# A change to a kernel

A Trainium2 kernel in raw Bass. Each change is traced through the code before it is run; then its result is given, and at the end why.

## The inputs

From the reference program:

~~~python
D_MODEL = 2048
BATCH = 1
SEQ = 256
DEPTH = 1
HEAD_DIM = 128
N_HEADS_DSA = 8
N_HEADS_MOBA = 8
KV_LATENT = 256
IDX_HEADS = 16
IDX_DIM = 64
DSA_TOPK_MAX = 256
MOBA_BLOCK = 256
MOBA_TOPK_MAX = 3
N_MEM = 256
N_HEADS_MEM = 4
D_FF = -(-8 * D_MODEL // (3 * 256)) * 256
ATTN_Q_BLOCK = 128
MOBA_Q_BLOCK = 64
DSA_WIDTH = N_HEADS_DSA * HEAD_DIM
MOBA_WIDTH = N_HEADS_MOBA * HEAD_DIM
MEM_WIDTH = N_HEADS_MEM * HEAD_DIM
SPLIT_SIZES = (DSA_WIDTH, KV_LATENT, IDX_HEADS * IDX_DIM, IDX_DIM, IDX_HEADS,
               MOBA_WIDTH, MOBA_WIDTH, MOBA_WIDTH, D_MODEL, D_MODEL)
IN_WIDTH = sum(SPLIT_SIZES)
ALPHA = (2.0 * DEPTH) ** 0.25
BETA = (8.0 * DEPTH) ** -0.25
LN_EPS = 1e-5
CHUNK = 64
Q_BLOCK = 128
N_HEADS = 4
BRANCH_W = N_HEADS * HEAD_DIM
N_BRANCH = 3
LEFT_CHUNKS = 8
BAND = (LEFT_CHUNKS + 1) * CHUNK
MAX_REL = 128
N_REL = 2 * MAX_REL + 1
QKVG_COLS = N_BRANCH * 4 * BRANCH_W
IN_COLS = QKVG_COLS + N_HEADS + N_BRANCH * D_MODEL
EPS = 1e-6
NEG = -1e30
def setup_inputs(seed=0):
    out = dict(first_inputs(seed))
    for name, value in second_inputs(seed + 1).items():
        if name != "x":
            out[name + "_2"] = value
    return out
def setup_inputs(seed=0):
    import zlib
    import numpy as np
    out = dict(_drawn_inputs(seed))
    spreads = {}
    factors = {'b_gate': 8.0,
     'kv_norm_g': 8.0,
     'idx_k_norm_g': 8.0,
     'idx_k_norm_b': 8.0,
     'norm_g_2': 7.067,
     'b_f_2': 64.0,
     'b_gate_2': 8.0,
     'qk_norm_g_2': 8.0}
    for name, (base, spread) in spreads.items():
        noise = np.random.default_rng([zlib.crc32(name.encode()), seed]).standard_normal(out[name].shape)
        drawn = base * np.exp(spread * noise) if base else spread * noise
        out[name] = __import__('jax').numpy.asarray(drawn.astype(out[name].dtype))
    for name, factor in factors.items():
        out[name] = (out[name] * factor).astype(out[name].dtype)
    return out
~~~

## The kernel

This version passes the check below. Parts that the changes do not touch are left out, as marked.

~~~python
from contextlib import ExitStack, contextmanager
import concourse.bass as bass
from concourse import mybir
F32 = mybir.dt.float32
F32R = mybir.dt.float32r
ACT = mybir.ActivationFunctionType
ALU = mybir.AluOpType
AX = mybir.AxisListType
ds = bass.ds
P = 128
S = 256
R = S // P
# ... lines 13 to 81 left out
    def next(self, name, n=1):
        self.local[name] = self.local.get(name, 0) + n
        return self.value(name)
# ... lines 85 to 112 left out
def two_blocks(nc, a, out, per):
    ctx = ExitStack()
    with ctx:
# ... lines 116 to 118 left out
        def sem(name):
            if name not in sems:
                sems[name] = ctx.enter_context(nc.semaphore("s_" + name))
            return sems[name]
# ... lines 123 to 195 left out
            ("oh", [P, H_DSA, S], F32R), ("ol", [P, H_DSA, S], F32R), ("gate_a", [P, R, D], F32))
        (_, _, v_dsa) = shared(
            ("pad1", [P, 2 * H_MOBA, S], F32), ("pad2", [P, R, H_MOBA * HD], F32),
            ("v_dsa", [P, R, H_DSA * HD], F32))
        (_, gate_b) = shared(("pad", [P, 3 * 8 * S], F32), ("gate_b", [P, R, D], F32))
        x_res = sb("x_res", [P, R, D])
        (mem_nat, mem_hl, kmem_t, vmem) = shared(
            ("mem_nat", [P, R, D], F32), ("mem_hl", [P, KT, 2, S], F32R),
            ("kmem_t", [P, H_MEM, S], F32), ("vmem", [P, R, H_MEM * HD], F32))
        (qmem_t, om_h, om_l) = shared(
            ("qmem_t", [P, H_MEM, S], F32), ("om_h", [P, H_MEM, S], F32R), ("om_l", [P, H_MEM, S], F32R))
        (ff_h, ff_l) = shared(("ff_h", [P, 4 * 4, S], F32R), ("ff_l", [P, 4 * 4, S], F32R))
        (_, more_stage, more_hi, more_lo) = shared(
            ("pad_more", [P, 32 * S], F32), ("more_stage", [P, MORE, GK, NB], F32),
            ("more_hi", [P, MORE, GK, NB], F32R), ("more_lo", [P, MORE, GK, NB], F32R))
        (q2_t, k2_t, v2, s2_t, y_h, y_l, gate2, merged2) = shared(
            ("q2_t", [P, H_B2, S], F32), ("k2_t", [P, H_B2, S], F32), ("v2", [P, R, BR_W], F32),
            ("s2_t", [P, H_B2, S], F32), ("y_h", [P, H_B2, S], F32R), ("y_l", [P, H_B2, S], F32R),
            ("gate2", [P, R, D], F32), ("merged2", [P, R, D], F32))
        lat_hi, lat_lo = oh[:, 0:2, :], ol[:, 0:2, :]
        mem_hi, mem_lo = mem_hl[:, :, 0, :], mem_hl[:, :, 1, :]
        x_in = gate_a
        ps = ctx.enter_context(nc.psum_tensor("b_ps", [P, 8, NB], F32))
        ACC, TP, SC, AUX, PT, OT = 0, 2, 4, 5, 6, 7
        MEM_SC, MEM_PT = (SC, AUX, PT, OT), (TP, TP + 1, SC, AUX)
        mem_exp = (logits[:, 0, :], logits[:, 1, :], nat[:, 0, :], nat[:, 1, :])
        mem_pt = (probs_t[:, :], aux_a[:, :], aux_b[:, :], silu_g[:, 0, :])
        mem_out = [ps[:, bank, 0:S] for bank in (PT, OT, TP, TP + 1)]
        def bank_of(t, normed):
            return (SC, PT)[t - 2] if normed and t in (2, 3) else TP + t % 2
        def columns(t):
            return [slice(2 * t + k - 4, 2 * t + k - 3) for k in range(2)]
        HEADS_IN = ((ACC, ACC + 1, SC, AUX), (TP, TP + 1, SC, AUX), (ACC, ACC + 1, PT, OT), (TP, TP + 1, SC, AUX),
                    (ACC, ACC + 1, PT, SC), (TP, TP + 1, ACC, ACC + 1), (PT, SC, TP, TP + 1), (ACC, ACC + 1, PT, SC))
        KEYS_MEM, QUERIES_MEM = (SC, AUX, PT, OT), (ACC, ACC + 1, SC, AUX)
        ext = nc.dram_tensor("rel_ext", [H_B2, 2 * S - 1], F32).ap()
        block = ctx.enter_context(nc.Block())
        def flat(x):
            return x.rearrange("p a n -> p (a n)")
        def width(g):
            return FIRST_W if isinstance(g, int) and 1 <= g // (KT // GK) < 2 else NB
        def landing(slot):
            return stage[:, slot] if slot < SLOTS else more_stage[:, slot - SLOTS]
        def upper(slot):
            return w_hi[:, slot] if slot < SLOTS else more_hi[:, slot - SLOTS]
        def rest(slot):
            return w_lo[:, slot] if slot < SLOTS else more_lo[:, slot - SLOTS]
        @block.sync
        def _(sp):
            c = Counts("sp", per)
            def group(w, row, col, n=NB):
                slot, ring = slot_of(c.local.get("g", 0) + c.base.get("g", 0))
                back = c.value("g", ring - 1)
                if some(back):
                    sp.wait_ge(sem("lo_done"), back)
                for at, width_, to in ((col, n, 0),) if n == NB else ((C_LAT, LAT, 0), (C_KIDX, KIDX_W, LAT)):
                    src = w[row:row + GK * P, ds(at, width_)].rearrange("(t p) n -> p t n", p=P)
                    sp.dma_start(landing(slot)[:, :, to:to + width_], src).then_inc(sem(f"landed{slot}"), 16)
                c.next("g")
            def blockw(w, row, col, kts=KT, n=NB):
                for j in range(kts // GK):
                    group(w, row + j * GK * P, col, n)
            def blocks(name, w, row, col, count, kts=KT):
                with c.loop(sp, name, count) as i:
                    blockw(w, row, col + i * NB, kts)
            def x_chunk(n):
                cols = slice(n * NB, (n + 1) * NB)
                sp.dma_start(x_in[:, :, cols], a["x"][:, cols].rearrange("(r p) n -> p r n", p=P))\
# ... lines 264 to 270 stand in the diff
            group(a["w_in"], 3 * GK * P, C_QIDX)
            x_chunk(2)
            x_chunk(3)
            for j in range(4, KT // GK):
                group(a["w_in"], j * GK * P, C_QIDX)
            blockw(a["w_in"], 0, C_LAT, n=FIRST_W)
            blockw(a["w_in"], 0, C_QIDX + NB)
            blocks("q_dsa", a["w_in"], 0, C_QDSA, 2)
            blocks("qk_m", a["w_in"], 0, C_QM, 4)
            for b in range(2):
                blockw(a["w_in"], 0, C_VM + b * NB)
            for b in range(H_DSA * HD // NB):
                slot = c.value("g") % SLOTS
                sp.wait_ge(sem("lo_done"), c.value("g", SLOTS - 1))
                src = a["w_uv"][b * 4 * LAT:(b + 1) * 4 * LAT, :].rearrange("(h t p) d -> t p h d", p=P, t=GK)
                for t in range(GK):
                    sp.dma_start(stage[:, slot, t, :].rearrange("p (h d) -> p h d", h=4), src[t])\
                      .then_inc(sem(f"landed{slot}"), 16)
                c.next("g")
            for gcol, wo in ((C_GA, a["w_o_dsa"]), (C_GB, a["w_o_moba"])):
                blocks(f"gate{gcol}", a["w_in"], 0, gcol, 4)
                blocks(f"up{gcol}", wo, 0, 0, 4, 8)
            blocks("w_out", a["w_out"], 0, 0, 4)
            blockw(a["w_kv_mem"], 0, 0)
            blockw(a["w_q_mem"], 0, 0)
            blockw(a["w_kv_mem"], 0, NB)
            for b in range(4):
                blockw(a["w_o_mem"], 0, b * NB, 4)
            for f0, nf in FFN_PARTS:
                with c.loop(sp, f"ffn_in{f0}", nf) as i:
                    blockw(a["w_ffn_in"], 0, (i + f0) * NB)
                    blockw(a["w_ffn_in"], 0, (i + f0) * NB + D_FF)
                if nf == 4:
                    blocks(f"ffn_out{f0}", a["w_ffn_out"], f0 * NB, 0, 4, 4 * nf)
                else:
                    for b in range(4):
                        blockw(a["w_ffn_out"], f0 * NB, b * NB, 4 * nf)
            for n in range(3):
                for b in range(4):
                    blockw(a["w_in_2"], 0, (4 * n + (0, 1, 3, 2)[b]) * BR_W)
                blocks(f"gate2_{n}", a["w_in_2"], 0, C_G2 + n * D, 4)
                with c.loop(sp, f"up2_{n}", 2) as i:
                    for b in range(2):
                        blockw(a["w_up_2"], n * BR_W, (i * 2 + b) * NB, 4)
            for b in range(4):
                blockw(a["w_out_2"], 0, b * NB)
            assert c.value("g") == N_GROUPS, (c.value("g"), N_GROUPS)
            for b in range(3):
                sp.wait_ge(sem("tile_out1"), c.at(f"final{b}"))
                sp.dma_start(out[:, b * NB:(b + 1) * NB].rearrange("(r p) n -> p r n", p=P),
                             x_res[:, :, b * NB:(b + 1) * NB]).then_inc(sem("out"), 16)
            for r in range(R):
                sp.wait_ge(sem(f"tile_out{r}"), c.at(f"last{r}"))
                sp.dma_start(out[r * P:(r + 1) * P, 3 * NB:], x_res[:, r, 3 * NB:]).then_inc(sem("out"), 16)
            sp.wait_ge(sem("out"), 16 * 5)
        @block.gpsimd
        def _(pool):
            c = Counts("pool", per)
            def load(dst, src, name, **how):
                pool.dma_start(dst, src, **how).then_inc(sem(name), 16)
            def rows(v):
                return v.partition_broadcast(P)
            pool.memset(ident[:, :], 0.0).then_inc(sem("pool_step"), 1)
            pool.wait_ge(sem("pool_step"), c.next("pool_step"))
            pool.affine_select(out=ident[:, :], in_=ident[:, :], compare_op=ALU.not_equal, fill=1.0,
                               base=0, pattern=[[-1, P]], channel_multiplier=1).then_inc(sem("ident"), 1)
            load(kv_g[:, :], rows(a["kv_norm_g"]), "small")
            load(ik_g[:, :], rows(a["idx_k_norm_g"]), "small")
            load(ik_b[:, :], rows(a["idx_k_norm_b"]), "small")
            pool.memset(ones[:, :], 1.0).then_inc(sem("pool_step"), 1)
            pool.wait_ge(sem("pool_step"), c.next("pool_step"))
            pool.memset(causal[:, :], 0.0).then_inc(sem("pool_step"), 1)
            pool.wait_ge(sem("pool_step"), c.next("pool_step"))
            pool.memset(strict_t[:, :], 0.0).then_inc(sem("pool_step"), 1)
            pool.wait_ge(sem("pool_step"), c.next("pool_step"))
            pool.memset(lower[:, :], 1.0).then_inc(sem("pool_step"), 1)
            pool.wait_ge(sem("pool_step"), c.next("pool_step"))
            pool.iota(bias_m[:, 0:P], pattern=[[1, P]], base=0, channel_multiplier=-1,
                      allow_small_or_imprecise_dtypes=True).then_inc(sem("pool_step"), 1)
            pool.wait_ge(sem("pool_step"), c.next("pool_step"))
            pool.iota(bias_m[:, P:CW], pattern=[[1, S]], base=-P, channel_multiplier=-1,
                      allow_small_or_imprecise_dtypes=True).then_inc(sem("pool_step"), 1)
            pool.wait_ge(sem("pool_step"), c.next("pool_step"))
            for t, (lo, hi) in enumerate(TILE_COLS):
                pool.affine_select(out=causal[:, lo:hi], in_=causal[:, lo:hi], compare_op=ALU.is_ge,
                                   fill=NEG, base=t * P, pattern=[[-1, hi - lo]], channel_multiplier=1)\
                    .then_inc(sem("pool_step"), 1)
                pool.wait_ge(sem("pool_step"), c.next("pool_step"))
                pool.affine_select(out=bias_m[:, lo:hi], in_=bias_m[:, lo:hi], compare_op=ALU.is_ge,
                                   fill=NEG, base=t * P, pattern=[[-1, hi - lo]], channel_multiplier=1)\
                    .then_inc(sem("pool_step"), 1)
                pool.wait_ge(sem("pool_step"), c.next("pool_step"))
            for t, (lo, hi) in enumerate(((0, S), (S, CW))):
                pool.affine_select(out=strict_t[:, lo:hi], in_=strict_t[:, lo:hi], compare_op=ALU.is_gt,
                                   fill=NEG, base=0, pattern=[[1, hi - lo]], channel_multiplier=-1)\
                    .then_inc(sem("pool_step"), 1)
                pool.wait_ge(sem("pool_step"), c.next("pool_step"))
            pool.affine_select(out=lower[:, :], in_=lower[:, :], compare_op=ALU.is_ge, fill=0.0,
                               base=0, pattern=[[-1, P]], channel_multiplier=1).then_inc(sem("pool_step"), 1)
            pool.wait_ge(sem("pool_step"), c.next("pool_step"))
# ... lines 371 to 375 left out
            for edge, at in ((row[:, 0:side], side), (row[:, side + 2 * MAX_REL + 1:], side + 2 * MAX_REL)):
                pool.tensor_copy(edge, row[:, at:at + 1].to_broadcast([H_B2, side])).then_inc(sem("pool_step"), 1)
                pool.wait_ge(sem("pool_step"), c.next("pool_step"))
# ... lines 379 to 433 left out
            pool.memset(upto[:, :, :], 1.0).then_inc(sem("pool_step"), 1)
            pool.wait_ge(sem("pool_step"), c.next("pool_step"))
            for t in range(R):
                pool.affine_select(out=upto[:, t, :], in_=upto[:, t, :], compare_op=ALU.is_ge, fill=0.0,
                                   base=-t * P, pattern=[[1, S]], channel_multiplier=-1).then_inc(sem("pool_step"), 1)
                pool.wait_ge(sem("pool_step"), c.next("pool_step"))
# ... lines 440 to 442 left out
            def centre_scale(n, r):
                x = x_res[:, r, n * NB:(n + 1) * NB]
                pool.tensor_scalar(x, x, mv[:, r, 0:1], rstd[:, r:r + 1], ALU.subtract, ALU.mult)\
                    .then_inc(sem("pool_step"), 1)
                c.next("pool_step")
            def weigh(n, r):
                cols = slice(n * NB, (n + 1) * NB)
                x = x_res[:, r, cols]
                pool.tensor_tensor(x, x, vec_a[:, cols], ALU.mult).then_inc(sem("pool_step"), 1)
                pool.wait_ge(sem("pool_step"), c.next("pool_step"))
                return pool.tensor_tensor(x, x, vec_b[:, cols], ALU.add)
            for m in range(3):
                if m == 0:
                    pool.wait_ge(sem("norm_ready"), 1)
                    for n in (2, 3):
                        for r in range(R):
                            centre_scale(n, r)
                        for r in range(R):
                            pool.wait_ge(sem("pool_step"), c.value("pool_step"))
# ... lines 462 to 464 left out
                else:
                    if m == 1:
                        for g in range(G_FFN, G_FFN + 2):
                            slot, _ = slot_of(g)
                            pool.wait_ge(sem("hi"), g + 1)
                            pool.wait_ge(sem("lo_done"), g)
                            pool.tensor_tensor(rest(slot), landing(slot), upper(slot).bitcast(F32), ALU.subtract)\
# ... lines 472 to 477 left out
                    third = c.value("pool_step")
# ... lines 479 to 482 left out
                    pool.wait_ge(sem("pool_step"), third)
# ... lines 484 to 507 left out
                pool.wait_ge(sem("tile_out1"), c.at(f"v2_{n}"))
                stage_heads(f"branch{n}", H_B2, q2_t if n < 2 else k2_t, v2)
                if n < 2:
                    pool.wait_ge(sem("tile_out1"), c.at(f"gates2_{n}"))
                    load(vec_a[:, :], rows(a["b_gate_2"][0, (n + 1) * D:(n + 2) * D]), "vec")
                if n == 0:
                    pool.wait_ge(sem("s_read"), c.at("forget"))
                    pool.wait_ge(sem("tile_out1"), c.at("ups0") + 4)
                    for h in range(H_B2):
                        for lo, hi in TILE_COLS:
                            src = bass.AP(tensor=ext.tensor, offset=ext.offset + h * (2 * S - 1) + P,
                                          ap=[[1, P], [1, hi - lo]])
                            load(bias4[:, h, lo:hi], src, "rel")
                            pool.wait_ge(sem("rel"), c.next("rel", 16))
                else:
                    merge(f"merge{n}", merged2, gate2, c.at(f"ups{n}"))
                    c.mark(f"summed_b{n}", "summed")
        @block.tensor
        def _(pe):
            c = Counts("pe", per)
            mm, T = nc.tensor.matmul, nc.tensor.transpose
            def group(kt, first, last, hi, lo, n=NB):
                slot, _ = slot_of(c.base.get("g", 0) + c.local.get("g", 0))
                pe.wait_ge(sem("lo_done"), c.next("lo_done"))
                for r in range(R):
                    half_group(slot, r, kt, first, last, hi, lo, n)
                c.next("g")
            def half_group(slot, r, kt, first, last, hi, lo, n=NB):
                if first and some(c.value(f"tile_out{r}")):
                    pe.wait_ge(sem(f"tile_out{r}"), c.value(f"tile_out{r}"))
                for t in range(GK):
                    rows = slice(r * P, (r + 1) * P)
                    for k, (x, w) in enumerate(((hi, upper), (hi, rest), (lo, upper))):
                        ins = mm(ps[:, ACC + r, 0:n], x[:, kt + t, rows], w(slot)[:, t, 0:n],
                                 start=first and t == 0 and k == 0, stop=last and t == GK - 1 and k == 2)
                if r == 1:
                    ins.then_inc(sem("w_used"), 1)
                elif last:
                    ins.then_inc(sem("tile0_done"), 1)
            def by_halves(n, kt, first, last, hi, lo, ready=None):
                slots = [slot_of(c.value("g") + i)[0] for i in range(n)]
                for r in range(R):
                    for i in range(n):
                        if ready:
                            ready(r, i)
                        if r == 0:
                            pe.wait_ge(sem("lo_done"), c.next("lo_done"))
                        half_group(slots[i], r, kt + i * GK, first and i == 0, last and i == n - 1, hi, lo)
                c.next("g", n)
            def weights(kts=KT, hi=x_hi, lo=x_lo, n=NB, hook=None, before=None, rows_last=0):
                groups = kts // GK
                for j in range(groups):
                    if before:
                        before(j)
                    if rows_last and j == groups - rows_last:
                        by_halves(rows_last, j * GK, j == 0, True, hi, lo)
                        break
                    group(j * GK, j == 0, j == groups - 1, hi, lo, n)
                    if hook:
                        hook(j)
                for r in range(R):
                    c.next(f"tile_out{r}")
            def heads_block(banks, hl, hook=None, before=None):
                others = c.value("heads_out")
                for j in range(KT // GK):
                    if before:
                        before(j)
                    slot, _ = slot_of(c.value("g"))
# ... lines 576 to 582 stand in the diff
                        if j == 0 and others:
                            pe.wait_ge(sem("heads_out"), max(1, others - 4 + n))
                        cols = slice(n * P, (n + 1) * P)
                        for t in range(GK):
                            mm(ps[:, bank, :], upper(slot)[:, t, cols], flat(hl[:, j * GK + t, :, :]),
                               start=j == 0 and t == 0, stop=False)
                        if not by_part:
                            for t in range(GK):
                                ins = mm(ps[:, bank, 0:S], rest(slot)[:, t, cols], hl[:, j * GK + t, 0, :],
                                         start=False, stop=last and t == GK - 1)
                        if last and n < 3:
                            ins.then_inc(sem("heads_done"), 1)
                    if by_part:
                        pe.wait_ge(sem("lo_done"), c.next("lo_done"))
                        for n, bank in enumerate(banks):
                            for t in range(GK):
                                ins = mm(ps[:, bank, 0:S], rest(slot)[:, t, n * P:(n + 1) * P],
                                         hl[:, j * GK + t, 0, :], start=False, stop=False)
                    ins.then_inc(sem("w_used"), 1)
                    c.next("g")
                    if hook:
                        hook(j)
                c.next("heads_out", 4)
            def turn(ready):
                pe.wait_ge(sem("tp_free"), c.value("tp_free"))
                for r in range(R):
                    ready(r)
                    for j in range(4):
                        ins = T(ps[:, TP + j // 2, (j % 2) * S + r * P:(j % 2) * S + (r + 1) * P],
                                nat[:, r, j * P:(j + 1) * P], ident[:, :])
                        if r == 1 and j % 2:
                            ins.then_inc(sem("tp_done"), 1)
                c.next("tp_free", 2)
            def left(r):
                pe.wait_ge(sem(f"tile_out{r}"), c.value(f"tile_out{r}"))
            def nat_ready(r):
                if r == 0:
                    pe.wait_ge(sem("nat_ready"), c.next("nat_ready"))
            def feed_batch(src, t):
                for kk in range(2):
                    for r in range(R):
                        ins = T(ps[:, TP + t % 2, kk * S + r * P:kk * S + (r + 1) * P],
                                src[:, r, (2 * t + kk) * P:(2 * t + kk + 1) * P], ident[:, :])
                ins.then_inc(sem("tp_done"), 1)
                c.next("tp_free")
            def keep_warm(n):
                for _ in range(n):
                    T(ps[:, OT, 0:P], ident[:, :], ident[:, :])
            def feed_first(src, ready, warm):
                pe.wait_ge(sem("tp_free"), c.value("tp_free"))
                for t in range(2):
                    ready(t)
                    feed_batch(src, t)
                warm()
                def before(j):
                    issued = min(j + 2, KT // 2)
                    pe.wait_ge(sem("tp_free"), c.value("tp_free", issued - j - 1))
                def after(j):
                    if j + 2 < KT // 2:
                        ready(j + 2)
                        feed_batch(src, j + 2)
                heads_block(HEADS_IN[0], x_hl, before=before, hook=after)
            def first_normed():
                def by_chunk(t):
                    if t < 3:
                        pe.wait_ge(sem("chunk"), t + 1)
                    elif t in (4, 6):
                        pe.wait_ge(sem("late_chunk"), t // 2 - 1)
# ... lines 651 to 711 left out
            for name in TOKENS["pe"]:
                pe.nop().then_inc(sem(name), 1)
# ... lines 714 to 1030 left out
        def _(act):
            c = Counts("act", per)
            def split():
                g = c.value("hi")
                if isinstance(g, int) and g >= N_GROUPS:
                    return
                slot, ring = slot_of(c.base.get("hi", 0) + c.local.get("hi", 0))
                parts = 2 if isinstance(g, int) and (width(g) == FIRST_W or G_UV <= g < G_UV + H_DSA * HD // NB) else 1
                act.wait_ge(sem(f"landed{slot}"), c.next(f"landed{slot}", 16 * parts))
                used = c.value("hi", ring - 1)
                if some(used):
                    act.wait_ge(sem("w_used"), used)
                n = width(g)
                act.activation(upper(slot)[:, :, 0:n], landing(slot)[:, :, 0:n], ACT.Copy)\
                   .then_inc(sem("hi"), 1)
                c.next("hi")
            def weights(kts=KT, hook=None, more=()):
                groups = kts // GK
                for j in range(groups):
                    for _ in range(1 if groups == 1 else 2 if j == 0 else 0 if j == groups - 1 else 1 + (j in more)):
                        split()
# ... lines 1052 to 1097 left out
                rows = slice(r * P, (r + 1) * P)
                dst = x_hi[:, 2 * t:2 * t + 2, rows]
                src = ps[:, TP + t, :].rearrange("p (k s) -> p k s", k=2)[:, :, rows]
                if scale is None:
                    ins = act.activation(dst, src, ACT.Copy)
                else:
                    for k in range(2):
                        ins = act.activation(dst[:, k, :], src[:, k, :], ACT.Identity,
                                             scale=scale[:, 2 * t + k:2 * t + k + 1])
                ins.then_inc(sem("hi_t"), 1)
            def feed_normed(m, scale=None, hook=None):
                def scaled(n, r):
                    x = x_res[:, r, n * NB:(n + 1) * NB]
                    return act.activation(x, x, ACT.Identity, bias=shift[:, r:r + 1], scale=rstd[:, r:r + 1])
                root(sd[:, 0:1])
                act.wait_ge(sem("norm_ready"), 2 * m)
                scaled(2, 0).then_inc(sem("scaled"), 1)
                for t in range(2):
                    hi_rows(t, 0, scale)
                split()
                scaled(1, 0)
                root(sd[:, 1:2])
                if m == 1:
                    split()
                act.wait_ge(sem("norm_ready"), 1 + 2 * m)
                scaled(1, 1).then_inc(sem("scaled"), 1)
                for t in range(2):
                    hi_rows(t, 1, scale)
                act.wait_ge(sem("ln_cols"), 2)
                for t in (2, 3):
                    act.wait_ge(sem("tp_done"), c.next("tp_done"))
                    for k, at in enumerate(columns(t)):
                        act.activation(nat[:, t - 2, k * S:(k + 1) * S], ps[:, bank_of(t, True), k * S:(k + 1) * S],
                                       ACT.Identity, bias=ln_bc[:, m - 1, at], scale=ln_gc[:, m - 1, at])                            .then_inc(sem("act_step"), 1)
                        c.next("act_step")
                    act.wait_ge(sem("act_step"), c.value("act_step"))
                    act.activation(x_hi[:, 2 * t:2 * t + 2, :], nat[:, t - 2, :].rearrange("p (k s) -> p k s", k=2),
                                   ACT.Copy).then_inc(sem("hi_t"), 1)
                    if t == 2:
                        scaled(2, 1).then_inc(sem("scaled"), 1)
                c.mark(f"turned{m}", "tp_done")
                scaled(3, 1).then_inc(sem("scaled"), 1)
                for j in range(KT // GK):
                    if 1 < j < KT // GK - 2:
                        hi_batch(x_hi[:, 2 * j + 4:2 * j + 6, :], j + 2, scale)
                    if 0 < j < KT // GK - 1:
                        split()
                    c.next("w_used")
                    if hook:
                        hook(j)
            def root(x):
                act.wait_ge(sem("var"), c.next("var"))
                act.activation(x, x, ACT.Sqrt).then_inc(sem("root"), 1)
            def exps():
                act.wait_ge(sem("nmax"), c.next("nmax"))
                c.next("s_read")
                for t, (lo, hi) in enumerate(TILE_COLS):
                    ins = act.activation(logits[:, 0, lo:hi], logits[:, 0, lo:hi], ACT.Exp,
                                         bias=nmax[:, t:t + 1], accum_out=rsum[:, t:t + 1])
                ins.then_inc(sem("exp_done"), 1)
            def probs_out(used):
                act.wait_ge(sem("t_done"), c.next("t_done"))
                act.wait_ge(sem(used), c.value(used))
                act.activation(probs_t[:, 0:CW], ps[:, PT, 0:CW], ACT.Copy).then_inc(sem("pt_ready"), 1)
            def out_hi(dst):
                act.wait_ge(sem("o_done"), c.next("o_done"))
                act.activation(dst, ps[:, OT, 0:S], ACT.Copy).then_inc(sem("oh_done"), 1)
            src = a["w_in"][0:GK * P, C_QIDX:C_QIDX + NB].rearrange("(t p) n -> p t n", p=P)
# ... lines 1166 to 1176 stand in the diff
            act.wait_ge(sem("ext"), 32)
            heads_of(0)
            weights()
            skip_block()
            def small_roots(j):
                if j in (3, 5):
                    root(sd[:, 0:R])
            weights(hook=small_roots)
            heads_of(1)
            c.next("tp_done", 2)
            for b in range(2):
                weights()
                heads_of(b + 2)
            for b in range(4):
                def index_pair(j):
                    if j in (0, 4):
                        for dst, bank in ((relu_s[:, :], AUX), (aux_b[:, 0:CW], OT)):
                            act.wait_ge(sem("idx_done"), c.next("idx_done"))
                            if c.value("relu_used", 1) > 0:
                                act.wait_ge(sem("relu_used"), c.value("relu_used", 1))
                            act.activation(dst, ps[:, bank, 0:CW], ACT.Relu).then_inc(sem("idx_read"), 1)
                            c.next("relu_used")
                weights(hook=index_pair)
                heads_of(b + 4)
            for b in range(2):
                def latent_hi(j):
                    if b == 0 and j == 0:
                        act.activation(lat_hi, lat_t[:, :, :], ACT.Copy).then_inc(sem("lat_hi"), 1)
                weights(hook=latent_hi)
                evac(lambda r: vm[:, r, b * NB:(b + 1) * NB])
            for b in range(H_DSA * HD // NB):
                weights(kts=GK)
                evac(lambda r: v_dsa[:, r, b * NB:(b + 1) * NB])
            c.mark("v_dsa", "tile_out1")
            tiles_a = c.value("tile_out1")
            with c.loop(act, "dsa", 4) as i:
                def aux_out(dst, used):
                    act.wait_ge(sem("x_done"), c.next("x_done"))
                    act.wait_ge(sem(used), c.value(used))
                    act.activation(dst[:, :], ps[:, AUX, :], ACT.Copy).then_inc(sem("x_ready"), 1)
                def dsa(j):
                    if j in (0, 2):
                        aux_out(aux_a, "s_done")
                    elif j in (1, 4):
                        if j == 4:
                            out_hi(flat(oh[:, ds(i * 2, 1), :]))
                        c.next("s_done")
                        exps()
                    elif j in (3, 6):
                        probs_out("o_done")
                    elif j == 7:
                        out_hi(flat(oh[:, ds(i * 2 + 1, 1), :]))
                weights(hook=dsa)
                skip_block()
            def up(name, gate, tiles):
                with c.loop(act, name, 4) as i:
                    g = gate[:, :, ds(i * NB, NB)]
                    for r in range(R):
                        act.wait_ge(sem(f"tile_out{r}"), i + tiles + 1)
                    act.activation(g, g, ACT.Sigmoid).then_inc(sem("gate_ready"), 1)
                    weights(kts=8)
                    skip_block()
            up("up_a", gate_a, tiles_a)
            tiles_b = c.value("tile_out1")
            with c.loop(act, "moba", 4) as i:
                def moba(j):
                    if j in (0, 3):
                        if j == 3:
# ... lines 1245 to 1442 left out
        def _(dve):
            c = Counts("dve", per)
            def split():
                g = c.value("lo_done")
                if isinstance(g, int) and g >= N_GROUPS:
                    return
                slot, _ = slot_of(c.base.get("lo_done", 0) + c.local.get("lo_done", 0))
                dve.wait_ge(sem("hi"), c.next("hi"))
                n = width(g)
                dve.tensor_tensor(rest(slot)[:, :, 0:n], landing(slot)[:, :, 0:n],
                                  upper(slot)[:, :, 0:n].bitcast(F32), ALU.subtract).then_inc(sem("lo_done"), 1)
                c.next("lo_done")
            def weights(kts=KT, hook=None, more=()):
                groups = kts // GK
                for j in range(groups):
                    for _ in range(1 if groups == 1 else 2 if j == 0 else 0 if j == groups - 1 else 1 + (j in more)):
                        split()
# ... lines 1460 to 1601 left out
                dve.tensor_scalar(sd[:, r:r + 1], mv[:, r, 1:2], 1.0, LN_EPS, ALU.mult, ALU.add)\
                    .then_inc(sem("var"), 1)
                if r == 0:
                    dve.wait_ge(sem("vec"), vecs)
                centre(slice(0, NB), (r,))
                dve.wait_ge(sem("root"), c.next("root"))
                dve.reciprocal(rstd[:, r:r + 1], sd[:, r:r + 1]).then_inc(sem("dve_step"), 1)
                dve.wait_ge(sem("dve_step"), c.next("dve_step"))
                dve.tensor_scalar(shift[:, r:r + 1], mv[:, r, 0:1], rstd[:, r:r + 1], -1.0, ALU.mult, ALU.mult)\
                    .then_inc(sem("norm_ready"), 1)
                c.next("norm_ready")
                for h in range(2):
                    cols = slice(h * NB // 2, (h + 1) * NB // 2)
                    x = x_res[:, r, cols]
                    dve.scalar_tensor_tensor(out=x, in0=x, scalar=rstd[:, r:r + 1], in1=vec_b[:, cols],
                                             op0=ALU.mult, op1=ALU.add).then_inc(sem("chunk"), 1)
            def scaled_batch(t):
                dve.wait_ge(sem("hi_t"), c.next("hi_t"))
                dve.tensor_tensor(x_lo[:, 2 * t:2 * t + 2, :], nat[:, t - 2, :].rearrange("p (k s) -> p k s", k=2),
                                  x_hi[:, 2 * t:2 * t + 2, :].bitcast(F32), ALU.subtract)\
                    .then_inc(sem("tp_free"), 1)
                c.next("tp_done")
                c.next("tp_free")
            def forget_weights():
                dve.wait_ge(sem("small2"), 128)
                dve.wait_ge(sem("wf_hi"), 1)
                dve.tensor_tensor(wf2[:, :, H_B2:], wf[:, :, :], wf2[:, :, 0:H_B2].bitcast(F32), ALU.subtract)\
                   .then_inc(sem("wf_split"), 1)
            def norm_and_feed(m, i, alpha, vecs, scale=None):
                residual(i, alpha, True, (0,))
                rows_normed(0, vecs)
                if m == 2:
                    forget_weights()
                residual(i, alpha, m == 2, (1,))
                for t in range(2):
                    lo_rows(t, 0, scale)
                if m == 1:
                    statistics(i, 1)
                rows_normed(1, vecs)
                for t in range(2):
                    lo_rows(t, 1, scale)
                if m == 1:
                    dve.wait_ge(sem("lo_done"), G_FFN + 2)
                    split()
                scaled_batch(2)
                split()
                scaled_batch(3)
                for j in range(KT // GK):
                    if 1 < j < KT // GK - 2:
                        lo_batch(x_hi[:, 2 * j + 4:2 * j + 6, :], x_lo[:, 2 * j + 4:2 * j + 6, :], j + 2, scale)
                    if 0 < j < KT // GK - 1:
                        split()
                    c.next("w_used")
            def norm_root(vecs):
                for r in range(R):
                    dve.bn_aggr(mv[:, r, :], flat(stats[:, r, :, :])).then_inc(sem("dve_step"), 1)
                    dve.wait_ge(sem("dve_step"), c.next("dve_step"))
                dve.wait_ge(sem("vec"), vecs)
                dve.tensor_scalar(sd[:, 0:R], mv[:, :, 1], 1.0, LN_EPS, ALU.mult, ALU.add)\
                    .then_inc(sem("var"), 1)
                centre(slice(0, NB // 2))
                dve.wait_ge(sem("root"), c.next("root"))
                dve.reciprocal(rstd[:, 0:R], sd[:, 0:R]).then_inc(sem("norm_ready"), 1)
                dve.wait_ge(sem("norm_ready"), c.next("norm_ready"))
                rescale(slice(0, NB // 2)).then_inc(sem("chunk"), 1)
            def norm_chunk(n):
                cols = slice(NB // 2, NB) if n == 0 else slice(NB, 2 * NB)
                centre(cols)
# ... lines 1670 to 1675 stand in the diff
                c.next("w_used")
            for _ in range(AHEAD):
                split()
            dve.wait_ge(sem("ext"), 32)
            def heads_of(b):
                dst, at = (qi_t, b) if b < 2 else (qd_t, b - 2) if b < 4 else (qkm_t, b - 4)
                heads_out(HEADS_IN[b], dst[:, at * 4:at * 4 + 4, :])
            heads_of(0)
            weights()
            for r in range(R):
                tile_done(r)
                dve.tensor_copy(lat_nat[:, r, :], ps[:, ACC + r, 0:LAT])
                dve.tensor_copy(kidx2[:, r, 0:IDX_D], ps[:, ACC + r, LAT:LAT + IDX_D])
                dve.tensor_scalar(w_idx[:, r, :], ps[:, ACC + r, LAT + IDX_D:FIRST_W],
                                  IDX_D ** -0.5 * IDX_H ** -0.5, None, ALU.mult)\
                   .then_inc(sem(f"tile_out{r}"), 1)
                c.next(f"tile_out{r}")
            def var_of(x, n, mean, eps):
                dve.tensor_scalar(sd[:, 0:n], x, mean, eps, ALU.mult, ALU.add).then_inc(sem("var"), 1)
            def inverse_of_root(n):
                dve.wait_ge(sem("root"), c.next("root"))
                dve.reciprocal(rstd[:, 0:n], sd[:, 0:n]).then_inc(sem("dve_step"), 1)
                dve.wait_ge(sem("dve_step"), c.next("dve_step"))
            def key_moments():
                for r in range(R):
                    dve.wait_ge(sem(f"tile_out{r}"), c.value(f"tile_out{r}"))
                    dve.bn_stats(stats[:, r, 0, :], kidx2[:, r, 0:IDX_D]).then_inc(sem("dve_step"), 1)
                    dve.wait_ge(sem("dve_step"), c.next("dve_step"))
                    dve.bn_aggr(mv[:, r, :], stats[:, r, 0, :]).then_inc(sem("dve_step"), 1)
                    dve.wait_ge(sem("dve_step"), c.next("dve_step"))
                var_of(mv[:, :, 1], R, 1.0, LN_EPS)
            def latent_squares():
                for r in range(R):
                    dve.tensor_tensor(aux_a[:, 0:LAT], lat_nat[:, r, :], lat_nat[:, r, :], ALU.mult)\
                        .then_inc(sem("dve_step"), 1)
                    dve.wait_ge(sem("dve_step"), c.next("dve_step"))
                    dve.tensor_reduce(ssq[:, r:r + 1], aux_a[:, 0:LAT], AX.X, ALU.add).then_inc(sem("dve_step"), 1)
                    dve.wait_ge(sem("dve_step"), c.next("dve_step"))
            def keys_normed():
                inverse_of_root(R)
                var_of(ssq[:, 0:R], R, 1.0 / LAT, LN_EPS)
                dve.wait_ge(sem("small"), 48)
                for r in range(R):
                    x = kidx2[:, r, 0:IDX_D]
                    dve.scalar_tensor_tensor(out=x, in0=x, scalar=mv[:, r, 0:1], in1=ik_g[:, :],
                                             op0=ALU.subtract, op1=ALU.mult).then_inc(sem("dve_step"), 1)
                    dve.wait_ge(sem("dve_step"), c.next("dve_step"))
                    dve.scalar_tensor_tensor(out=x, in0=x, scalar=rstd[:, r:r + 1], in1=ik_b[:, :],
                                             op0=ALU.mult, op1=ALU.add).then_inc(sem("dve_step"), 1)
                    dve.wait_ge(sem("dve_step"), c.next("dve_step"))
                    ins = dve.tensor_copy(kidx2[:, r, IDX_D:2 * IDX_D], x)
                ins.then_inc(sem("nat_ready"), 1)
            def latent_normed():
                inverse_of_root(R)
                for r in range(R):
                    ins = dve.scalar_tensor_tensor(out=lat_nat[:, r, :], in0=lat_nat[:, r, :],
                                                   scalar=rstd[:, r:r + 1], in1=kv_g[:, :],
                                                   op0=ALU.mult, op1=ALU.mult)
                ins.then_inc(sem("nat_ready"), 1)
            def small_norms(j):
                if j == 1:
                    key_moments()
                elif j == 2:
                    latent_squares()
                elif j == 4:
                    keys_normed()
                elif j == 6:
# ... lines 1743 to 2171 left out
~~~

## The check

Each version is built for the chip and then run in the instruction-level simulator with its race detector on. The run must end, and the outputs must be finite and agree with the reference within bounds. A version can fail by a data race, a semaphore race, a deadlock, NaN or inf, wrong values, a read of memory that it has not written, or a refusal by the build. The simulator fills memory that was never written with NaN and refuses most reads of bytes that still belong to an earlier tile.

## Change 1, to the kernel above

~~~diff
--- before.py
+++ after.py
@@ -264,7 +264,7 @@
                   .then_inc(sem(f"x_in{n}"), 16)
             x_chunk(0)
             c.next("g")
-            sp.wait_ge(sem("x_in0"), 16)
+            sp.wait_ge(sem("pool_step"), 3)
             group(a["w_in"], GK * P, C_QIDX)
             x_chunk(1)
             group(a["w_in"], 2 * GK * P, C_QIDX)
@@ -576,7 +576,7 @@
                     last = j == KT // GK - 1
                     by_part = c.value("g") == 0
                     if by_part:
-                        pe.wait_ge(sem("hi"), 1)
+                        pe.wait_ge(sem("first_hi"), 1)
                     else:
                         pe.wait_ge(sem("lo_done"), c.next("lo_done"))
                     for n, bank in enumerate(banks):
@@ -1166,11 +1166,15 @@
             act.dma_start(stage[:, 0, :, :], src).then_inc(sem("landed0"), 16)
             for name in TOKENS["act"]:
                 act.nop().then_inc(sem(name), 1)
-            split()
+            c.next("landed0", 16)
+            c.next("hi")
             for t in range(KT // 2):
                 hi_batch(x_hi[:, 2 * t:2 * t + 2, :], t)
                 if t > 0:
                     split()
+                else:
+                    act.wait_ge(sem("first_hi"), 1)
+                    act.nop().then_inc(sem("hi"), 1)
                 c.next("w_used")
             for _ in range(AHEAD):
                 split()
@@ -1670,6 +1674,9 @@
                 rescale(cols).then_inc(sem("chunk"), 1)
             for name in TOKENS["dve"]:
                 dve.nop().then_inc(sem(name), 1)
+            dve.wait_ge(sem("landed0"), 16)
+            dve.tensor_copy(upper(0), landing(0)).then_inc(sem("first_hi"), 1)
+            dve.wait_ge(sem("first_hi"), 1)
             for t in range(KT // 2):
                 lo_batch(x_hi[:, 2 * t:2 * t + 2, :], x_lo[:, 2 * t:2 * t + 2, :], t)
                 split()
~~~

### Trace

1. The hunks, in order.
 - SP: `sp.wait_ge(sem("x_in0"), 16)` becomes `sp.wait_ge(sem("pool_step"), 3)`, ahead of the load of weight group 1 into `landing(1)`.
 - PE, `heads_block`: the `by_part` wait changes from `hi` to a new semaphore `first_hi`, before the reads of `upper(0)`.
 - ACT: the first `split()` becomes two count advances, `c.next("landed0", 16)` and `c.next("hi")`. At t = 0 a wait on `first_hi` and a nop incrementing `hi` are added.
 - DVE: a wait on `landed0`, a `tensor_copy` from `landing(0)` to `upper(0)` that increments `first_hi`, and a wait on `first_hi`, all before the first `lo_batch`.

2. SP: can the value 3 be reached, and by one history only? Pool runs `pool.memset(ident...)` for 1, then the `affine_select` that increments `ident`, three loads, `memset(ones)` for 2 and `memset(causal)` for 3. Each of these `pool_step` increments is followed by Pool's own wait on that value before the next one is issued. The printed start of Pool waits on nothing from SP, PE, ACT or DVE. So 3 arrives, and only after 1 and 2. Later increments raise the value further and leave a `>=` wait satisfied. No clear is printed near it.

3. Did the removed `x_in0` wait protect memory? Before it, SP issues `x_chunk(0)` into `x_in[:, :, 0:512]`, and after it `group(..., GK * P, C_QIDX)` into slot 1. These destinations are different tensors, `gate_a` and `stage`. For g = 1, `back = c.value("g", ring - 1)` is not positive on the first round of the ring, so no slot is being reused. Transfers in flight together carry separate semaphores, `x_in{n}` and `landed{slot}`. SP itself never reads chunk 0. The readers of the chunk have a `ready(t)` hook in `feed_first`; its definition for this first pass is left out, but it sits on PE and is unchanged. The old wait was pacing as far as the printed lines show.

4. PE: does `first_hi >= 1` cover all that `hi >= 1` covered? Under `by_part` the first loop reads `upper(slot)` with slot 0, and `flat(hl[...])`. `upper(0)` is now written by the DVE copy, whose own completion increments `first_hi`. The increment is attached to the producing engine instruction, which the Trainium skill's PSUM page gives as a completion signal. `hl` is ordered by `before(j)`: at j = 0 `issued` is 2 and the wait is on `c.value("tp_free", 1)`, one batch finished. The second loop reads `rest(0)` after `pe.wait_ge(sem("lo_done"), ...)`. For j = 1 and later `by_part` is false and `lo_done` is used as before. Closed.

5. ACT counts. The old first `split()` took `landed0` to 16 and `hi` to 1. The two `c.next` calls give the same numbers without instructions. At t = 1 `split()` sees `hi` = 1, therefore slot 1, waits `landed1` for 16 and increments `hi` to 2. At t = 7 the last split of that loop handles group 7. The loop issues seven real splits and one nop, eight increments in all, the same as before. The next visit to slot 0 waits `landed0` for 32, which is right after the two loads.

6. Can the nop's `hi` increment come too early? The skill warns that an increment on a nop does not signal completion of earlier work on that engine. Here the nop follows `act.wait_ge(sem("first_hi"), 1)`, and the work that `hi` = 1 stands for is the DVE copy, not ACT's. That copy has completed when `first_hi` is 1. ACT's `hi_batch(0)` may still be running, but its result is announced separately, as `lo_batch` uses it. Could the increment to 2 overtake the nop? The t = 1 activation is issued later on the same stream, so the sequencer has executed the nop first. Closed.

7. DVE: is `landed0 >= 16` a full landing of group 0? ACT's `act.dma_start(stage[:, 0, :, :], src).then_inc(sem("landed0"), 16)` is the first user. Could a second load into slot 0 fill the count? SP's next load of slot 0 waits `lo_done >= 1`, and that comes from the DVE's split of group 0, after this wait. So the 16 belong to one transfer. `landing(0)` is `stage[:, 0]`, fully written by that transfer.

8. DVE: read after write on `upper(0)`. The first `split()` computes `rest(0) = landing(0) - upper(0)`. The skill's VectorE page says that same-engine order alone does not make this safe; `dve.wait_ge(sem("first_hi"), 1)` stands between. The split also waits `hi >= 1`, which the nop supplies. The write of `rest(0)` touches other bytes.

9. Who overwrites `upper(0)` later? ACT's split for the next group in slot 0. It waits `landed0` for 32 and `w_used`, which follows PE's reads and the `lo_done` wait. ACT has also waited `first_hi`, so the write after the DVE copy is ordered.

10. Is there a cycle? DVE needs `landed0`, from a DMA that ACT issues before any wait of the new code. The copy sets `first_hi`. PE transposes batches 0 and 1 without needing `hi`, and these raise `tp_done`. ACT does `hi_batch(0)`, finds `first_hi`, executes the nop. DVE does `lo_batch(0)`, which gives `tp_free` = 1, then `split()` with `hi` = 1, giving `lo_done` = 1. PE at j = 0 needs `tp_free` 1, `first_hi` and then `lo_done` 1. It commits `w_used` and feeds batch 2. At a middle trip, t = 3, ACT's split and DVE's split pair as before; at t = 7 likewise. No arrow leads back to the copy.

11. Operand legality and values. `tensor_copy` reads F32 SBUF and writes F32R SBUF, both from partition 0, with the same [P, GK, NB] shape, n being 512 for group 0. DVE already writes F32R in `rest(slot)` by subtraction. Does DVE's copy round to F32R as ACT's Copy did? The Trainium skill does not say. The split is self-consistent: `rest` is formed from the `upper` actually stored. A slightly different rounding leaves hi + lo equal to the weight within the low part's precision. The damage would arise only if the copy left unrounded bits which the PE then dropped; no printed line shows that. As a one-source fp32 SBUF copy it may hold the port shared with GpSimd, which costs Pool time and not correctness.

12. Other readers of `hi`: Pool waits `g + 1` for FFN groups, and the total is unchanged. The new semaphore `first_hi` has one increment and three waits at 1. It is made on first use by `sem(name)`. One more semaphore is small growth.

13. Forecast. Nothing found fails. The riskiest new access is PE's read of `upper(0)` written by DVE instead of ACT, closed by `pe.wait_ge(sem("first_hi"), 1)` against the copy's own increment; DVE's re-read is closed by its own wait. What remains is the rounding of the F32R copy and the left-out lines. The version is expected to pass.

Verdict before the run: it passes the check (chance of passing: 88 in 100).

### Result

The version passed the check. It also gave the right result on a Trainium2 chip.

## Why change 1 passed

A near version failed with a semaphore race:

~~~text
SemaphoreRace: Activation (I-10862) increments semaphore 138:s_hi from 1 to 2 and is not ordered after DVE (I-13656)'s wait for it >= 1, which can be met by DVE (I-13652) (incremented it to 1) and also by this update: on hardware the wait may pass after either.
~~~

From that version to this one:

~~~diff
--- before.py
+++ after.py
@@ -577,5 +577,5 @@
                     by_part = c.value("g") == 0
                     if by_part:
-                        pe.wait_ge(sem("hi"), 1)
+                        pe.wait_ge(sem("first_hi"), 1)
                     else:
                         pe.wait_ge(sem("lo_done"), c.next("lo_done"))
@@ -1173,4 +1173,7 @@
                 if t > 0:
                     split()
+                else:
+                    act.wait_ge(sem("first_hi"), 1)
+                    act.nop().then_inc(sem("hi"), 1)
                 c.next("w_used")
             for _ in range(AHEAD):
@@ -1673,5 +1676,6 @@
                 dve.nop().then_inc(sem(name), 1)
             dve.wait_ge(sem("landed0"), 16)
-            dve.tensor_copy(upper(0), landing(0)).then_inc(sem("hi"), 1)
+            dve.tensor_copy(upper(0), landing(0)).then_inc(sem("first_hi"), 1)
+            dve.wait_ge(sem("first_hi"), 1)
             for t in range(KT // 2):
                 lo_batch(x_hi[:, 2 * t:2 * t + 2, :], x_lo[:, 2 * t:2 * t + 2, :], t)
~~~

The easiest thing to break was the meaning of `hi >= 1`: weight group 0 is now copied by DVE, while ACT still increments `hi` for the later groups. In the near version the DVE `tensor_copy` raised `hi` itself, and nothing held ACT's first `split()` at t = 1 (group 1) behind that copy. That split needs only its landing and the transposes, and those need no `hi`.

ACT's increment could therefore satisfy DVE's `>= 1` wait before group 0's copy had completed. The message says so: DVE (I-13652) and Activation (I-10862) can both meet the wait of I-13656. Likely that wait is the one in DVE's first `split()`. The message does not name PE's `by_part` wait on `hi`.

Now only the copy increments `first_hi`, and PE and DVE wait on it before using `upper(0)`. All printed increments of `hi` come from ACT: the nop after `act.wait_ge(sem("first_hi"), 1)`, then the splits, in that order. So `hi` reaches 1 only after the copy, and 2 after that. The nop's increment reports a copy already known complete, so the PSUM page's warning about trailing nops does not apply. The deciding rule is the message's: a wait must not be satisfiable by an update that is ordered neither after the wait nor after the increments that it counts.

The trace in hindsight. Step 6 decided it: the nop "follows `act.wait_ge(sem("first_hi"), 1)`", and ACT's increment to 2 comes later on the same stream. Steps 4 and 8 close the two direct readers of the copy. Recounted: seven splits plus one nop make eight `hi` increments, and `first_hi` has one increment and three waits.

Steps 3, 5 and 7 rest on the left-out `slot_of` for the ring, and step 3 also on the left-out `ready` hook of the first pass. Step 11 left open whether the DVE copy into F32R gives acceptable values; the simulator pass and the right result on the chip settle that for these inputs. Step 13 called PE's read the riskiest access, whereas the near run failed on DVE's wait for `hi`.

To carry over. When one item of a counted semaphore's work moves to another engine, check that the remaining engine's later increments are ordered after the first wait or after the increments that it counts. Giving the moved work its own semaphore, and letting the original engine wait on it before making the first increment, kept the count single-sourced here.
